# A change to a kernel

A Trainium2 kernel in Tile. Each change is traced through the code before it is run; then its result is given, and at the end why.

## The inputs

From the reference program:

~~~python
D_MODEL = 1024
BATCH = 1
SEQ = 1024
DEPTH = 1
GRID_W = 64
CTX_LEN = 256
D_MIX = D_MODEL
SSD_WIDTH = D_MIX // 2
SSD_HEADDIM = 64
SSD_HEADS = SSD_WIDTH // SSD_HEADDIM
SSD_GROUPS = 2
HEADS_PER_GROUP = SSD_HEADS // SSD_GROUPS
SSD_STATE = 128
SSD_CONV = 3
SSD_CHUNK = 128
XBC_WIDTH = SSD_WIDTH + 2 * SSD_GROUPS * SSD_STATE
FNET_WIDTH = D_MIX // 4
FNET_GROUPS = 4
FNET_GDIM = FNET_WIDTH // FNET_GROUPS
POOL_WINDOWS = (2, 4, 8, 16)
POOL_WIDTH = D_MIX // 4
POOL_GDIM = POOL_WIDTH // len(POOL_WINDOWS)
D_FF = 256 * ((8 * D_MODEL // 3 + 255) // 256)
FFN_CONV = 3
OFF_Z = 0
OFF_XBC = OFF_Z + SSD_WIDTH
OFF_DT = OFF_XBC + XBC_WIDTH
OFF_FNET = OFF_DT + 2 * SSD_HEADS
OFF_POOL = OFF_FNET + FNET_WIDTH
N_IN = OFF_POOL + POOL_WIDTH
ALPHA = (2.0 * DEPTH) ** 0.25
BETA = (8.0 * DEPTH) ** -0.25
EPS = 1e-6
kernel_name = "hybrid_ssd_fourier_pool_convffn_prefix"
~~~

The reference program's inputs, by name, type and shape:

~~~text
x: float32 [1, 1024, 1024]
c: float32 [1, 1024]
ctx: float32 [1, 256, 1024]
c_ctx: float32 [1024]
w_ada: float32 [1, 1024, 6144]
b_ada: float32 [1, 6144]
w_in: float32 [1, 1024, 2064]
ssd_conv_w: float32 [1, 3, 1024]
ssd_conv_b: float32 [1, 1024]
ssd_dt_bias: float32 [1, 2, 8]
ssd_a_log: float32 [1, 2, 8]
ssd_d: float32 [1, 8]
ssd_norm_w: float32 [1, 512]
fnet_w: float32 [1, 4, 64, 64]
pool_w: float32 [1, 4, 64, 64]
pool_scale: float32 [1, 256]
w_out: float32 [1, 1024, 1024]
ln1_g: float32 [1, 1024]
ln1_b: float32 [1, 1024]
ffn_w_up: float32 [1, 1024, 5632]
ffn_conv_w: float32 [1, 3, 3, 5632]
ffn_conv_b: float32 [1, 5632]
ffn_w_down: float32 [1, 2816, 1024]
ln2_g: float32 [1, 1024]
ln2_b: float32 [1, 1024]
~~~

## The kernel

This version passes the check below. Parts that the changes do not touch are left out, as marked.

~~~python
import math
from contextlib import ExitStack
import concourse.bass as bass
import concourse.tile as tile
from concourse import mybir
from concourse._compat import with_exitstack
F32 = mybir.dt.float32
F32R = mybir.dt.float32r
AF = mybir.ActivationFunctionType
ALU = mybir.AluOpType
PSUM = bass.MemoryType.PSUM
P = 128
D = 1024
T = 1024
NT = T // P
KD = D // P
NCTX = 256
DFF = 2816
NPAIR = DFF // P
ALPHA = 2.0 ** 0.25
EPS = 1e-6
def rev_ap(t, hi, n):
    a = t[:, hi : hi + 1]
    return bass.AP(a.tensor, a.offset, [list(a.ap[0]), [-1, n]])
# ... lines 25 to 30 left out
):
    nc = tc.nc
    V, S, G, TE = nc.vector, nc.scalar, nc.gpsimd, nc.tensor
# ... lines 34 to 36 left out
    cp = ctx.enter_context(tc.tile_pool(name="cp", bufs=1))
    hp = ctx.enter_context(tc.tile_pool(name="hp", bufs=1))
    psx = [None, None, None]
    def open_psum(na, nb):
        if psx[0] is not None:
            psx[0].close()
        psx[:] = ExitStack(), na, nb
        psx.append(psx[0].enter_context(tc.tile_pool(name=f"ps{na}", bufs=1, space=PSUM, reuse_waits="tile")))
    open_psum(3, 2)
    sm = ctx.enter_context(tc.tile_pool(name="sm", bufs=2))
    qp = ctx.enter_context(tc.tile_pool(name="qp", bufs=1))
    slx = ExitStack()
    sl = slx.enter_context(tc.tile_pool(name="sl", bufs=1))
    def psa(name):
        return psx[-1].tile([P, 1024], F32, tag="A", name=name, bufs=psx[1])
    def psb(name):
        return psx[-1].tile([P, 512], F32, tag="B", name=name, bufs=psx[2])
    def qt(tag, name, shape=(P, 1024), dt=F32):
        return qp.tile(list(shape), dt, tag=tag, name=name)
    rings = {"raw": ("wr0", "wr1"), "W": ("W0", "W1"), "EM": ("EM0", "EM1"), "wp": ("w0", "w1")}
    rings["EU"] = ("EM0", "q12", "EM1", "q13")
    turn = {}
    def ring(key, name, shape=(P, 1024), dt=F32):
        i = turn[key] = turn.get(key, -1) + 1
        return qt(rings[key][i % len(rings[key])], name, shape, dt)
    def half(tag, name, shape=(P, 512), dt=F32):
        return sl.tile(list(shape), dt, tag=tag, name=name, bufs=2)
    xr = {}
    def load_x(t):
        xr[t] = qt(f"q{t}", f"xr{t}")
        nc.sync.dma_start(xr[t], x[t * P : (t + 1) * P, :])
    load_x(0)
    ident = cp.tile([P, P], F32, name="ident")
    nc.sync.dma_start(ident, k_mat[:, 0, :])
    mat = sl.tile([P, 3, P], F32, name="mat")
# ... lines 72 to 76 left out
    for i, src in enumerate((c, c_ctx, ssd_conv_w, ssd_conv_b, ssd_norm_w, pool_scale, b_ada[:, 0:2048])):
# ... lines 78 to 88 left out
    col = cp.tile([P, 70], F32, name="col")
    V.tensor_copy(col, tp[:, :70])
    V.tensor_scalar(col[:, 62:70], col[:, 62:70], 1.0, None, op0=ALU.add)
    epsc = cp.tile([P, 1], F32, name="epsc")
    V.memset(epsc, EPS)
    sil = cp.tile([P, KD, 32], F32, tag="sil", name="sil")
# ... lines 95 to 97 left out
    def cw(tap, tl):
        return col[:, 16 + tap * 8 + tl : 17 + tap * 8 + tl]
    def cb(tl):
        return col[:, 40 + tl : 41 + tl]
    def htile(tag, name):
        return hp.tile([P, KD, 512], F32R, tag=tag, name=name)
    def newton(r, v, n, name):
        t = sm.tile([P, n], F32, tag=f"rt{n}", name=f"{name}_t")
        if n == 1:
            V.tensor_scalar(t, r, r, v, op0=ALU.mult, op1=ALU.mult)
            V.tensor_scalar(t, t, -0.5, 1.5, op0=ALU.mult, op1=ALU.add)
            q = sm.tile([P, n], F32, tag=f"rq{n}", name=f"{name}_q")
# ... lines 110 to 114 left out
        q = sm.tile([P, n], F32, tag=f"rq{n}", name=f"{name}_q")
        V.tensor_tensor(q, r, t, op=ALU.mult)
        return q
    def rstd(var, n, name, scale=1.0):
        v = sm.tile([P, n], F32, tag=f"rv{n}", name=f"{name}_v")
        V.tensor_scalar(v, var, scale, EPS, op0=ALU.mult, op1=ALU.add)
        s = sm.tile([P, n], F32, tag=f"rs{n}", name=f"{name}_s")
        S.activation(s, v, AF.Sqrt)
        r = sm.tile([P, n], F32, tag=f"rr{n}", name=f"{name}_r")
        V.reciprocal(r, s)
        return newton(r, v, n, name)
    def ln_stats(srcs, name):
        n = len(srcs)
        mv = sm.tile([P, n, 2], F32, tag=f"bmv{n}", name=f"{name}_mv")
        for i, src in enumerate(srcs):
            st = sm.tile([P, 2, 6], F32, tag="bst", name=f"{name}_st{i}")
# ... lines 131 to 134 left out
        nmr = sm.tile([P, n], F32, tag=f"nmr{n}", name=f"{name}_nmr")
# ... lines 136 to 139 left out
        return mv[:, :, 0], r, nmr
    def modulate(xns, c0, c1, sc, sh, hi, lo, tmps, lo_eng, name, via_act=False):
        n = len(xns)
        w, kk = n * P, 4 // n
# ... lines 144 to 165 left out
    def cycle(*items):
        st = [-1]
        def nxt():
            st[0] += 1
            return items[st[0] % len(items)]
        return nxt
    def split(raw, hi, lo, eng=None):
        S.activation(hi, raw, AF.Identity)
        return (eng or G).tensor_tensor(lo, raw, hi.bitcast(F32), op=ALU.subtract)
    ZW = 264
    def wraw(name):
        return ring("raw", name, [P, 4, ZW])
    wtags = cycle(("wh0", "wl0"), ("wh1", "wl1"))
    def wblock(c0, name, tags=None):
        raw = wraw(f"{name}_r")
        rv = raw[:].rearrange("p a b -> p (a b)")[:, 0:1024].rearrange("p (k n) -> p k n", n=P)
        nc.sync.dma_start(rv, w_in[:, c0 : c0 + P].rearrange("(k p) n -> p k n", p=P))
        th, tl = tags or wtags()
        wh, wl = qt(th, f"{name}_h", [P, KD, P], F32R), qt(tl, f"{name}_l", [P, KD, P], F32R)
        split(rv, wh[:], wl[:], V)
        return wh, wl
    def zload(j, q):
        raw = wraw(f"zb{j}{q}_r")
        rows = w_in[q * 512 : (q + 1) * 512, :].rearrange("(k p) n -> p k n", p=P)
        if j == 0:
            nc.sync.dma_start(raw[:, :, 0:16], rows[:, :, 1536:1552])
            nc.sync.dma_start(raw[:, :, 16:ZW], rows[:, :, 0:248])
        else:
            nc.sync.dma_start(raw, rows[:, :, 248:512])
        return raw
    def zsplit(j, q, raw, tags):
        wh, wl = qt(tags[0], f"zb{j}{q}_h", [P, 4, ZW], F32R), qt(tags[1], f"zb{j}{q}_l", [P, 4, ZW], F32R)
        split(raw[:], wh[:], wl[:], G if (j, q) == (1, 1) else V)
        return wh, wl
    wa = {}
    watag = cycle(*(f"q{i}" for i in range(8, 14)))
    def load_wa(qd):
        for kk in range(KD):
            if kk % 2 == 0:
                t = qt(watag(), f"wa{qd}{kk}", [P, 2, 2, 256])
            wa[qd, kk] = t[:, kk % 2]
            src = w_ada[kk * P : (kk + 1) * P, 0:2048].rearrange("p (s n) -> p s n", s=2)
            nc.sync.dma_start(wa[qd, kk], src[:, :, qd * 256 : qd * 256 + 256])
    zb = {}
    ztags = {(0, 0): ("wh0", "wl0"), (0, 1): ("wh1", "wl1"), (1, 0): ("X0", "X1"), (1, 1): ("X2", "X3")}
    def load_z(q):
        zr = [zload(j, q) for j in range(2)]
        for j in range(2):
            zb[j, q] = zsplit(j, q, zr[j], ztags[j, q])
# ... lines 215 to 227 left out
    ada1 = sl.tile([P, 2, 8, 2], F32, name="ada1")
# ... lines 229 to 244 left out
    def latents(gi, c0, c1):
        modulate([xr[4 * gi + i] for i in range(4)], c0, c1, lambda k: ada1[:, 1, k, 0:1], lambda k: ada1[:, 0, k, 0:1],
                 lambda a, b: hh[gi][:, a:b, :], lambda a, b: hl[gi][:, a:b, :], lambda: tmps()(), cycle(V), f"h{gi}")
    def norm(dst, src, mu, r, nmr, i, eng):
        if eng is S:
            S.activation(dst, src, AF.Identity, bias=nmr[:, i : i + 1], scale=r[:, i : i + 1])
        else:
            eng.tensor_scalar(dst, src, mu[:, i : i + 1], r[:, i : i + 1], op0=ALU.subtract, op1=ALU.mult)
# ... lines 253 to 255 left out
    def d3(name):
        return sl.tile([P, 10, 16], F32, name=name)
    dtr = sl.tile([P, 10, 16], F32, tag="dtr", name="dtr")
    zs = nc.dram_tensor("z_scratch", [T, 512], F32, kind="Internal").ap()
    def dt_perm(ap):
        return ap.rearrange("p (d g h) -> p d g h", d=2, g=2)
    def dt_out(tl):
        return dtr[:, tl, :].rearrange("p (g d h) -> p d g h", d=2, g=2)
    def zmm(pt, j, t, k, first, last):
        wh, wl = zb[j, k // 4]
        ah = hh[t // 4][:, k, (t % 4) * P : (t % 4 + 1) * P]
        al = hl[t // 4][:, k, (t % 4) * P : (t % 4 + 1) * P]
        for i, (a, b) in enumerate(((ah, wh), (ah, wl), (al, wh))):
            TE.matmul(pt[:, j * 512 : j * 512 + ZW], a, b[:, k % 4, :], start=first and i == 0, stop=last and i == 2)
    def z_out(t, pt):
        V.tensor_copy(dt_out(t), dt_perm(pt[:, 0:16]))
        zst = ring("EM", f"zst{t}", [P, 512])
        S.activation(zst[:, 0:248], pt[:, 16:ZW], AF.Silu)
        S.activation(zst[:, 248:512], pt[:, 512 : 512 + ZW], AF.Silu)
        nc.sync.dma_start(zs[t * P : (t + 1) * P, :], zst)
    ahead = [psa(f"pz{t}") for t in range(3)]
    def z_part(qd, ts):
        for t in ts:
            for j in range(2):
                for k in range(2 * qd, 2 * qd + 2):
                    zmm(ahead[t], j, t, k, k == 0, k == KD - 1)
# ... lines 282 to 295 left out
    def z_tile(t):
        pt = psa(f"pz{t}")
        for j in range(2):
            for k in range(KD):
                zmm(pt, j, t, k, k == 0, k == KD - 1)
        z_out(t, pt)
    z_tile(3)
    latents(1, 0, 8)
    adar = nc.dram_tensor("ada_scratch", [32, P], F32, kind="Internal").ap()
# ... lines 305 to 307 left out
    def ada_piece(i):
        j, kk, q = i // 16, (i % 16) // 2, i % 2
        o = 2048 + j * 2048 + q * 1024
        if i % 16 < 2:
            aacc[j, q] = qt(f"q{6 + q}", f"aacc{j}{q}")
            G.memset(aacc[j, q], 0.0)
            nc.sync.dma_start(aacc[j, q][0:1, :], b_ada[0:1, o : o + 1024])
        t = qt(ptags[i], f"wad{i}")
        nc.sync.dma_start(t, w_ada[kk * P : (kk + 1) * P, o : o + 1024])
        av = aacc[j, q][:]
        V.scalar_tensor_tensor(av, t, sil[:, kk, 0:1], av, op0=ALU.mult, op1=ALU.add)
    def ada_rows(j):
        assert npiece[0] >= 16 * (j + 1)
        pt = psb(f"pada{j}")
        arw = half("xw", f"arw{j}")
        for b in range(4):
            TE.matmul(pt[32 * b : 32 * b + 32, :], ones[:, 0:32], aacc[j, b // 2][:, (b % 2) * 512 : (b % 2) * 512 + 512],
                      start=True, stop=True)
        S.copy(arw, pt)
        for b in range(4):
            nc.sync.dma_start(adar[j * 16 + b * 4 : j * 16 + b * 4 + 4, :].rearrange("(o a) b -> o (a b)", o=1),
                              arw[32 * b : 32 * b + 1, :])
    npiece = [0]
    def pieces(n):
        for _ in range(n):
            if npiece[0] < 32:
                ada_piece(npiece[0])
                npiece[0] += 1
# ... lines 336 to 348 left out
    def proj_feat(w, pt, mids=()):
        mids = list(mids)
        wh, wl = w
        for k in range(KD):
            for i, (a, b) in enumerate(((wh, hh), (wh, hl), (wl, hh))):
                for q in range(2):
                    TE.matmul(pt[:, q * 512 : q * 512 + 512], a[:, k, :], b[q][:, k, :],
                              start=k == 0 and i == 0, stop=k == KD - 1 and i == 2)
            if k % 2 == 1 and mids:
                for f in mids.pop(0):
                    f()
    def proj_ctx(whk, wlk, pt):
        i = 0
        for k in range(KD):
            ch_, cl_ = hch[k // 4][:, k % 4, :], hcl[k // 4][:, k % 4, :]
            for a, b in ((whk(k), ch_), (whk(k), cl_), (wlk(k), ch_)):
                TE.matmul(pt[:, 0:NCTX], a, b, start=i == 0, stop=i == 23)
                i += 1
    def dt_ctx():
        pt = psb("pdtc")
        proj_ctx(lambda k: zb[0, k // 4][0][:, k % 4, 0:P], lambda k: zb[0, k // 4][1][:, k % 4, 0:P], pt)
        dct = half("xw", "dct", [P, NCTX])
        V.tensor_copy(dct[0:16, :], pt[0:16, 0:NCTX])
        return dct
    par = sl.tile([P, 40], F32, name="par")
# ... lines 374 to 377 left out
    pe = sl.tile([P, 2, 17], F32, name="pe")
    nc.sync.dma_start(pe, k_pool)
    parp = sl.tile([P, 32], F32, name="parp")
# ... lines 381 to 383 left out
    def b10(ap):
        return ap.unsqueeze(1).broadcast_to([P, 10, 16])
    dtv, etot, ecs, ncs, ldt = (d3(n) for n in ("dtv", "etot", "ecs", "ncs", "ldt"))
    nea = sl.tile([P, 16], F32, name="nea")
    wdec = sl.tile([P, 10, 16], F32, name="wdec")
    scr = nc.dram_tensor("cs_scratch", [P, P], F32, kind="Internal").ap()
    dts = {}
    def dsel(ap, d):
        return ap.rearrange("p (t d h) -> p t d h", d=2, h=4)[:, :, d, :]
    def dv(t, tl, d):
        return t[:, tl, :].rearrange("p (g d h) -> p g d h", g=2, d=2)[:, :, d, :]
# ... lines 395 to 420 left out
        S.activation(dt3, dt1, AF.Exp, scale=-1.0)
# ... lines 422 to 443 left out
    def decay_c():
        csf = dts["cs"].rearrange("p t n -> p (t n)")
        pt = psb("pcsT")
        TE.transpose(pt[:, 0:P], csf[:, 0:128], ident)
        csT = half("xw", "csT", [P, P])
        V.tensor_copy(csT, pt[:, 0:P])
        nc.sync.dma_start(scr, csT)
    blocks = [("B", 4), ("C", 6), ("B", 5), ("C", 7), ("x", 0), ("x", 1), ("x", 2), ("x", 3)]
    bT, cT, btok, xtok = [None] * 2, [None] * 2, [None] * 2, [None] * 4
    btc = sl.tile([P, 2, 256], F32, name="btc")
    xtc = [None]
    def xch(ch):
        return xtok[ch // 2][:, ch % 2, :]
    def conv1d(pt, n, tl, acc):
        S.activation(acc[:, 0:n], pt[:, 0:n], AF.Identity, bias=cb(tl), scale=cw(1, tl))
        V.scalar_tensor_tensor(acc[:, 1:n], pt[:, 0 : n - 1], cw(0, tl), acc[:, 1:n], op0=ALU.mult, op1=ALU.add)
        V.scalar_tensor_tensor(acc[:, 0 : n - 1], pt[:, 1:n], cw(2, tl), acc[:, 0 : n - 1], op0=ALU.mult, op1=ALU.add)
        S.activation(acc[:, 0:n], acc[:, 0:n], AF.Silu)
# ... lines 462 to 502 left out
    ms = nc.dram_tensor("m_scratch", [NT, P, 1024], F32, kind="Internal").ap()
    later = mybir.dt.uint32
    skip = sl.tile([P, NT, 8], F32, name="skip")
    below = sl.tile([P, P], F32, name="below")
    V.tensor_tensor(below, ones, tri_f, op=ALU.subtract)
    junk = sl.tile([P, P], F32, name="junk")
    def chunk_pre(ch, g):
# ... lines 510 to 512 left out
        gt = sl.tile([P, P], F32, tag="gt", name=f"gt{ch}{g}", bufs=2)
        V.tensor_copy(gt, pg[:, 0:P])
        gd = sm.tile([P, 1], F32, tag="gd", name=f"gd{ch}{g}")
# ... lines 516 to 520 left out
        E, U = eu[:, 0], eu[:, 1]
# ... lines 522 to 536 left out
    def pre(n):
        return [lambda a=pres.pop(0): chunk_pre(*a) for _ in range(min(n, len(pres)))]
    dct = [None]
    def dtc():
        dct[0] = dt_ctx()
# ... lines 542 to 557 left out
    ss = nc.dram_tensor("s_scratch", [NT, P, 2, 512], F32, kind="Internal").ap()
    def xweight(eng, src, tl, d, name):
        xw = half("xw", name, [P, 2, 256])
        eng.tensor_tensor(xw[:].rearrange("p g (h q) -> p g h q", q=64),
                          src.rearrange("p (g h q) -> p g h q", g=2, q=64),
                          dv(wdec, tl, d).unsqueeze(3).broadcast_to([P, 2, 4, 64]), op=ALU.mult)
        return xw
    stag = [cycle("q6", "q7"), cycle("q12", "q13")]
    state = [None, None]
    def init_state(d):
        pt = psb(f"pinit{d}")
        xw = [xweight(V if j else G, xtc[0][:, j, :], 8 + j, d, f"xwc{d}{j}") for j in range(2)]
        for g in range(2):
            for j in range(2):
                TE.matmul(pt[:, g * 256 : g * 256 + 256], btc[:, j, g * P : g * P + P], xw[j][:, g, :],
                          start=j == 0, stop=j == 1)
        state[d] = qt(stag[d](), f"st{d}_0", [P, 2, 256])
        S.copy(state[d], pt[:].rearrange("p (g n) -> p g n", g=2))
        nc.sync.dma_start(ss[7 * d][:, d, :], state[d][:].rearrange("p g n -> p (g n)"))
# ... lines 577 to 582 left out
        dst, src = qt(stag[d](), f"st{d}_{n + 1}", [P, 2, 256]), state[d]
# ... lines 584 to 589 left out
    def steps(n):
        return [lambda: state_step(n, 0), lambda: state_step(n, 1)]
    PQW = [None]
    def four_weights():
        pq = qt("q15", "PQW", [P, 768])
        G.memset(pq, 0.0)
        PQ = pq[:, 0:512].rearrange("p (j q n) -> p j q n", j=2, q=2)
# ... lines 597 to 614 left out
    def four_fold(j, f, tag):
# ... lines 616 to 625 left out
        for a, src, op in ((0, fe, ALU.add), (1, fe, ALU.subtract), (2, fo, ALU.subtract), (3, fo, ALU.add)):
# ... lines 627 to 631 left out
        ex = sm.tile([P, 4], F32, tag="fex", name=f"fex{j}")
# ... lines 633 to 638 left out
    def four_chan(j, f4t, ex):
        PQ = PQW[0][0]
# ... lines 641 to 649 left out
        yx = sm.tile([P, 3], F32, tag="fyx", name=f"fyx{j}")
# ... lines 651 to 655 left out
        py = psa(f"py{j}")
# ... lines 657 to 665 left out
        def strided(ap, first, step, n):
            a = ap[:, first : first + 1]
            return bass.AP(a.tensor, a.offset, [list(a.ap[0]), [step, n]])
# ... lines 669 to 679 left out
    W = T + 32
    def proj_p(j, w, mids):
        pt = psa(f"pp{j}")
        proj_feat(w, pt, mids)
        t = qt(f"q{8 + j}", f"pT{j}", [P, W])
        G.memset(t[:, 0:16], 0.0)
        G.memset(t[:, T + 16 : W], 0.0)
        S.copy(t[:, 16 : T + 16], pt)
        return t
    def pool_sums(j, p):
        def wt(name):
            return ring("W", f"{name}_{j}", [P, W])
        s2, s4 = wt("s2"), wt("s4")
# ... lines 693 to 706 left out
    def pool_res(j, p):
        for hf in range(2):
            r = slice(hf * 64, hf * 64 + 64)
            s = psums[j][hf]
            V.scalar_tensor_tensor(p[r, 24 : T + 8], s[r, 24 : T + 8], pe[r, j, 16:17], p[r, 24 : T + 8],
                                   op0=ALU.mult, op1=ALU.subtract)
            for a, b in ((16, 0), (T + 8, 8)):
                V.tensor_tensor(s[r, a : a + 8], s[r, a : a + 8], pe[r, j, b : b + 8], op=ALU.mult)
                V.tensor_tensor(p[r, a : a + 8], s[r, a : a + 8], p[r, a : a + 8], op=ALU.subtract)
    def pool_mix(j, p):
        pool_res(j, p)
        pw = PQW[0][1]
        pts = [psb(f"ppool{j}{q}") for q in range(2)]
        for q in range(2):
            TE.matmul(pts[q], pw[:, j, :], p[:, 16 + q * 512 : 528 + q * 512], start=True, stop=True)
        for q in range(2):
            S.activation(p[:, q * 512 : q * 512 + 512], pts[q], AF.Identity, scale=col[:, 52 + j : 53 + j])
# ... lines 724 to 728 left out
    def chunk_load(ch):
        M = ring("EM", f"M{ch}", [P, 8, P])
        nc.sync.dma_start(M[:].rearrange("p a b -> p (a b)"), ms[ch])
        st = ring("S", f"S{ch}", [P, 2, 512])
        nc.sync.dma_start(st, ss[ch])
        zz = half("bc", f"z{ch}")
        nc.sync.dma_start(zz, zs[ch * P : (ch + 1) * P, :])
        loads[ch] = M, st, zz
    rings["S"] = ("q10", "q11")
    rings["t1"] = ("q4",)
    def chunk_y(ch):
        l = slice(ch * P, ch * P + P)
        xt = xch(ch)
        M, st, zz = loads[ch]
        y = half("xw", f"y{ch}")
        G.tensor_tensor(y[:].rearrange("p (h q) -> p h q", q=64), xt.rearrange("p (h q) -> p h q", q=64),
                        skip[:, ch, :].unsqueeze(2).broadcast_to([P, 8, 64]), op=ALU.mult)
        t1 = ring("t1", f"t1_{ch}", [P, 2, 2, 256])
# ... lines 747 to 754 left out
        for i in range(8):
            TE.matmul(pd[:, i * 64 : i * 64 + 64], M[:, i, :], xt[:, i * 64 : i * 64 + 64], start=True, stop=True)
        for g in range(2):
            V.tensor_tensor(t1[:, g].rearrange("p d (h q) -> p (d h) q", q=64),
# ... lines 759 to 765 left out
        ssq = sm.tile([P, 2], F32, tag="ss", name=f"ss{ch}")
# ... lines 767 to 769 left out
        r = sm.tile([P, 2], F32, tag="sr", name=f"sr{ch}")
        S.activation(r, ssq, AF.Ln, bias=epsc, scale=1.0 / 256.0)
        S.activation(r, r, AF.Exp, scale=-0.5)
        return ch, y, yv, ssq, r
    def chunk_norm(ch, y, yv, ssq, r):
        v = sm.tile([P, 2], F32, tag="sv", name=f"sv{ch}")
        V.tensor_scalar(v, ssq, 1.0 / 256.0, EPS, op0=ALU.mult, op1=ALU.add)
        r = newton(r, v, 2, f"ssn{ch}")
        V.tensor_tensor(yv, yv, r.unsqueeze(2).broadcast_to([P, 2, 256]), op=ALU.mult)
    def chunk_out(ch, y, *_):
        py = psb(f"pyt{ch}")
        for k in range(4):
            TE.transpose(py[:, k * P : k * P + P], y[:, k * P : k * P + P], ident)
        if yT[ch // 2] is None:
            yT[ch // 2] = qt(ytag[ch // 2], f"yT{ch // 2}", [P, 4, 256])
        for k in range(4):
            S.activation(yT[ch // 2][:, k, (ch % 2) * P : (ch % 2) * P + P], py[:, k * P : k * P + P], AF.Identity,
                         scale=col[:, 48 + k : 49 + k])
    def Y(i):
        def f():
            if i > 0:
                chunk_norm(*lastc[0])
            if i < NT:
                cur = chunk_y(order[i])
            if i > 0:
                chunk_out(*lastc[0])
            if i < NT:
                lastc[0] = cur
            if i + 2 < NT:
                chunk_load(order[i + 2])
        return f
    KO = (0, 1, 2, 3, 4, 6, 5, 7)
    wotag = [("wh0", "wl0"), ("wh1", "wl1"), ("X2", "X3"), ("q6", "q15"), ("q14", "q1"), ("q0", "q12"), ("q8", "q9"),
             ("W0", "W1")]
    wo, g1b = {}, [None]
    def wo_prep(i):
        if i == 0:
            g1b[0] = qt("q5", "g1b")
            nc.sync.dma_start(g1b[0], adar[0:8, :].rearrange("a b -> (a b)").partition_broadcast(P))
        k = KO[i]
        raw = ring("raw", f"wor{k}")
        nc.sync.dma_start(raw, w_out[k * P : (k + 1) * P, :])
        (G if i % 2 else V).tensor_tensor(raw, raw, g1b[0], op=ALU.mult)
        wo[k] = qt(wotag[i][0], f"woh{k}", dt=F32R), qt(wotag[i][1], f"wol{k}", dt=F32R)
        split(raw[:], wo[k][0][:], wo[k][1][:], V if i % 2 else G)
    yh, yl = [None, None], [None, None]
    leng = cycle(G, V)
    def yhl():
        if yh[0] is None:
            for q in range(2):
                yh[q], yl[q] = htile(f"H{q}", f"yh{q}"), htile(f"H{2 + q}", f"yl{q}")
    def y_split(*prs):
        yhl()
        for pr in prs:
            q, s = pr // 2, slice((pr % 2) * 256, (pr % 2) * 256 + 256)
            split(yT[pr][:], yh[q][:, 0:4, s], yl[q][:, 0:4, s], leng())
    def fp_split(*js):
        yhl()
        for j in js:
            yy = (f0[0], f1[0], p0, p1)[j]
            for q in (1, 0):
                split(yy[:, q * 512 : q * 512 + 512], yh[q][:, 4 + j, :], yl[q][:, 4 + j, :], leng())
    xatag = ("X0", "EM0", "q7", "q13", "q3", "q2", "q4", "q5")
    xa = [None] * NT
    def out_mm(pt, t, k, first, last):
        q = t // 4
        a = yh[q][:, k, (t % 4) * P : (t % 4 + 1) * P]
        b = yl[q][:, k, (t % 4) * P : (t % 4 + 1) * P]
        for i, (u, v) in enumerate(((a, wo[k][0]), (a, wo[k][1]), (b, wo[k][0]))):
            for nb in range(2):
                TE.matmul(pt[:, nb * 512 : nb * 512 + 512], u, v[:, nb * 512 : nb * 512 + 512],
                          start=first and i == 0, stop=last and i == 2)
    def out_tiles(ts, mids={}):
        pts = [psa(f"pout{t}") for t in ts]
        for i, k in enumerate(KO):
            for f in mids.get(i, ()):
                f()
            for t, pt in zip(ts, pts):
                out_mm(pt, t, k, i == 0, i == KD - 1)
        for t, pt in zip(ts, pts):
            xa[t] = qt(xatag[t], f"xa{t}")
            nc.sync.dma_start(xa[t], x[t * P : (t + 1) * P, :])
            V.scalar_tensor_tensor(xa[t], xa[t], ALPHA, pt, op0=ALU.mult, op1=ALU.add)
# ... lines 853 to 892 left out
    post = ctx.enter_context(tc.tile_pool(name="post", bufs=1, reuse_waits="tile"))
    lng = qt("EM1", "ln1g")
    nc.sync.dma_start(lng, ln1_g[0].partition_broadcast(P))
    lnb = post.tile([P, D], F32, tag="p1", name="ln1b")
    nc.sync.dma_start(lnb, ln1_b[0].partition_broadcast(P))
    a2r = post.tile([16, P], F32, tag="p2", name="a2r")
    nc.sync.dma_start(a2r, adar[8:24, :])
    xd = nc.dram_tensor("x_scratch", [T, D], F32, kind="Internal").ap()
    xnc = cycle(lambda n: qt("q10", n), lambda n: qt("q11", n), lambda n: post.tile([P, D], F32, tag="p0", name=n))
    def post1(t):
        st = ln_stats([xa[t]], f"pn1_{t}")
        V.scalar_tensor_tensor(xa[t], xa[t], st[0], lng, op0=ALU.subtract, op1=ALU.mult)
        V.scalar_tensor_tensor(xa[t], xa[t], st[1], lnb, op0=ALU.mult, op1=ALU.add)
        nc.sync.dma_start(xd[t * P : (t + 1) * P, :], xa[t])
        st = ln_stats([xa[t]], f"ln2_{t}")
        xn = xnc()(f"xn{t}")
        norm(xn, xa[t], *st, 0, V if t < 2 else S)
        return xn
    h2h, h2l = [None, None], [None, None]
    rings["ht2"] = ("wr0", "wr1")
    httmp = cycle(lambda: qt("X1", "h2t", [P, 512]), lambda: post.tile([P, 512], F32, tag="p3", name="h2t"))
    ht4 = cycle(*[lambda g=g: qt(g, "h2t", [P, 512]) for g in ("wr0", "wr1", "X1")], lambda: post.tile([P, 512], F32, tag="p3", name="h2t"))
    def post2(ts, xns):
        q = ts[0] // 4
        if h2h[q] is None:
            h2h[q], h2l[q] = htile(f"H{q}", f"h2h{q}"), htile(f"H{2 + q}", f"h2l{q}")
        o = (min(ts) % 4) * P
        xs = [xn for _, xn in sorted(zip(ts, xns), key=lambda a: a[0])]
        modulate(xs, 0, 8, lambda k: ada2[:, 8 + k : 9 + k], lambda k: ada2[:, k : k + 1],
                 lambda a, b: h2h[q][:, a:b, o : o + 2 * P], lambda a, b: h2l[q][:, a:b, o : o + 2 * P],
                 lambda: (ht4 if ts[0] > 4 else httmp)()(),
                 cycle(G) if ts[0] > 1 else cycle(G, V), f"h2_{ts[0]}", 2 if ts[0] == 1 else 1)
# ... lines 925 to 927 left out
    ada2 = cp.tile([P, 16], F32, name="ada2")
# ... lines 929 to 934 left out
    post2((7, 6), n76)
    n32 = post1(3), post1(2)
    post2((5, 4), n54)
    out_tiles((1,))
    n1 = post1(1)
    out_tiles((0,))
    KS, PS = 3, 5
    KD0 = KD - 2 * KS
    K2, K1 = KD0, KD - KS
    chan = [(n // 2) + (n % 2) * NPAIR for n in range(2 * NPAIR)]
    utags = cycle(("wh0", "wl0"), ("wh1", "wl1"))
    anchor = [None]
    def up_raw(ct):
        raw = ring("ht2", f"wur{ct}", [P, KD, P])
        nc.sync.dma_start(raw, w_up[:, ct * P : (ct + 1) * P].rearrange("(k p) n -> p k n", p=P))
        return raw
    def up_split(ct, raw):
        th, tl = utags()
        wh, wl = qt(th, f"wuh{ct}", [P, KD, P], F32R), qt(tl, f"wul{ct}", [P, KD, P], F32R)
        anchor[0] = split(raw[:], wh[:], wl[:])
        return wh, wl
    def up_weights(n):
        return up_split(chan[n], up_raw(chan[n]))
    cvtag = cycle("p0", "p1", "p2")
    def cvt(name, shape=(P, T)):
        return post.tile(list(shape), F32, tag=cvtag(), name=name)
    ffc = cp.tile([P, 440], F32, tag="sil", name="ffc")
    ffr = post.tile([110, 4, P], F32, tag="p2", name="ffr")
    cwv = ffn_conv_w[0].rearrange("a b (i n) -> (a b i) n", n=P)
    for j in range(3):
        nc.sync.dma_start(ffr[:, j, :], cwv[j * 110 : j * 110 + 110, :])
    nc.sync.dma_start(ffr[0:66, 3, :], cwv[330:396, :])
    nc.sync.dma_start(ffr[66:110, 3, :], ffn_conv_b[0].rearrange("(i n) -> i n", n=P))
    taps = [(dy, dx) for dy in (-1, 0, 1) for dx in (-1, 0, 1) if (dy, dx) != (0, 0)]
    units = []
    seen = set()
    def down_unit(u):
        group, t, nb = u
        xt = post.tile([P, 512], F32, tag="xt", name=f"xt{group[0][0]}_{t}_{nb}", bufs=3)
        xs = xd[t * P : (t + 1) * P, nb * 512 : nb * 512 + 512]
        nc.sync.dma_start(xt, xs)
        pt = psb(f"pdn{group[0][0]}_{t}_{nb}")
        n = 3 * len(group)
        i = 0
        for _, gh, gl, wd in group:
            a, b = gh[:, t * P : (t + 1) * P], gl[:, t * P : (t + 1) * P]
            for u_, v_ in ((a, 0), (a, 1), (b, 0)):
                TE.matmul(pt, u_, wd[nb][:, v_, :], start=i == 0, stop=i == n - 1)
                i += 1
        if (t, nb) in seen:
            V.tensor_tensor(xt, xt, pt, op=ALU.add)
        else:
            V.scalar_tensor_tensor(xt, xt, ALPHA, pt, op0=ALU.mult, op1=ALU.add)
            seen.add((t, nb))
        nc.sync.dma_start(xs, xt)
    lastv = [None]
    def conv2d(pt, ct, rows, acc=None):
        before = lastv[0] if acc is None else None
        if acc is None:
            acc = cvt(f"cv2_{ct}")
        pv = pt[:].rearrange("p (r w) -> p r w", w=64)
        av = acc[:].rearrange("p (r w) -> p r w", w=64)
        for a, b in rows:
            S.activation(acc[:, a * 64 : b * 64], pt[:, a * 64 : b * 64], AF.Identity, bias=ffc[:, 396 + ct : 397 + ct],
                         scale=ffc[:, 176 + ct : 177 + ct])
            for i, (dy, dx) in enumerate(taps):
                w = (dy + 1) * 3 + dx + 1
                r0, r1 = max(a, -dy), min(b, 16 - max(0, dy))
                c0, c1 = max(0, -dx), 64 - max(0, dx)
                dst = av[:, r0:r1, c0:c1]
                with tc.issue_after(before.ins) if before and i == 0 else ExitStack():
                    last = V.scalar_tensor_tensor(dst, pv[:, r0 + dy : r1 + dy, c0 + dx : c1 + dx],
                                                  ffc[:, w * 44 + ct : w * 44 + ct + 1], dst, op0=ALU.mult, op1=ALU.add)
        lastv[0] = last
        return acc
    def up_half(pt, w, q):
        for k in range(KD):
            for j, (a, b) in enumerate(((w[0], h2h), (w[0], h2l), (w[1], h2h))):
                TE.matmul(pt[:, q * 512 : q * 512 + 512], a[:, k, :], b[q][:, k, :],
                          start=k == 0 and j == 0, stop=k == KD - 1 and j == 2)
    def slot():
        if units:
            down_unit(units.pop(0))
    wu = {0: up_weights(0), 1: up_weights(1)}
    n0 = post1(0)
# ... lines 1020 to 1022 left out
    ctx.enter_context(psx[0])
    utags = cycle(("q6", "q15"), ("wh0", "wl0"), ("wh1", "wl1"))
    wu[2] = up_weights(2)
    first = [psa(f"pu_{n}") for n in range(3)]
# ... lines 1027 to 1034 left out
    post2((1, 0), (n1, n0))
    begun = conv2d(first[0], chan[0], [(9, 16)])
    g2b = post.tile([P, D], F32, tag="p3", name="g2b")
    nc.sync.dma_start(g2b, adar[24:32, :].rearrange("a b -> (a b)").partition_broadcast(P))
    utags = cycle(("wh0", "wl0"), ("wh1", "wl1"))
    TTAG = iter(("q0", "q1", "q8", "q9", "q12", "q14", "q2", "q3", "q4"))
    Tt = [[qt(next(TTAG), f"T{j}_{k}", [P, 2, 512], F32R) for k in range(KS)] for j in (1, 2, 3)]
    t4r = [qt("q13", "t4r0", [P, 2, 512]), qt("EM0", "t4r1", [P, 512])]
    eng = cycle(V)
    def t4raw(k):
        return t4r[0][:, k, :] if k < 2 else t4r[1][:]
    def combine(k):
        ta, b22 = qt("q5", f"ta{k}", [P, 2, 512]), qt("q7", f"tb{k}", [P, 512])
        def whole(dst, q, kt):
            eng().tensor_tensor(dst, h2h[q][:, kt, :].bitcast(F32), h2l[q][:, kt, :].bitcast(F32), op=ALU.add)
        b11, b12, b21 = ta[:, 0, :], ta[:, 1, :], t4raw(k)
        whole(b11, 0, K1 + k)
        whole(b12, 1, K1 + k)
        whole(b22, 1, K2 + k)
        whole(b21, 0, K2 + k)
        eng().tensor_tensor(b11, b12, b11, op=ALU.subtract)
        eng().tensor_tensor(b12, b22, b12, op=ALU.subtract)
        eng().tensor_tensor(b22, b22, b11, op=ALU.subtract)
        eng().tensor_tensor(b21, b21, b22, op=ALU.subtract)
        for j, src in ((0, b11), (1, b22), (2, b12)):
            split(src, Tt[j][k][:, 0, :], Tt[j][k][:, 1, :], eng())
    def last_t4():
        for k in range(KS):
            split(t4raw(k), h2h[1][:, K1 + k, :], h2l[1][:, K1 + k, :], eng())
    STAG = ("q5", "q7", "q13", "EM0")
    vw, gw, sw, raws = {}, {}, {}, {}
    def pair_raw(i):
        raws[i] = up_raw(chan[2 * i]), up_raw(chan[2 * i + 1])
    def pair_value(i):
        vw[i] = up_split(chan[2 * i], raws[i][0])
    def split_s(i, j, src):
        split(src, sw[i][j][:, 0], sw[i][j][:, 1])
    def pair_sums(i):
        v, g = raws[i]
        sw[i] = {j: qt(STAG[j - 1], f"S{j}_{i}", [P, 2, KS, P], F32R) for j in range(1, 5)}
        a11, a12, a21, a22 = v[:, K1 : K1 + KS, :], v[:, K2 : K2 + KS, :], g[:, K1 : K1 + KS, :], g[:, K2 : K2 + KS, :]
        G.tensor_tensor(a21, a21, a22, op=ALU.add)
        G.tensor_tensor(a11, a21, a11, op=ALU.subtract)
        split_s(i, 2, a11)
        split_s(i, 1, a21)
        G.tensor_tensor(a12, a12, a11, op=ALU.subtract)
        split_s(i, 4, a12)
        G.tensor_tensor(a11, a22, a11, op=ALU.subtract)
        split_s(i, 3, a11)
    def pair_gate(i):
        n = KD - KS
        wh, wl = qt("X0", f"gwh{i}", [P, n, P], F32R), qt("EM1", f"gwl{i}", [P, n, P], F32R)
        g = raws.pop(i)[1]
        split(g[:, 0:n, :], wh[:], wl[:])
        gw[i] = wh, wl
    def mm(dst, a, b, start=False):
        n = len(a)
        for k in range(n):
            for j, (u, w) in enumerate(((0, 0), (0, 1), (1, 0))):
                TE.matmul(dst, a[k][u], b[k][w], start=start and k == 0 and j == 0, stop=k == n - 1 and j == 2,
                          skip_group_check=True)
    def wk(w, k0, n=KS):
        return [(w[0][:, k, :], w[1][:, k, :]) for k in range(k0, k0 + n)]
    def sk(i, j):
        return [(sw[i][j][:, 0, k, :], sw[i][j][:, 1, k, :]) for k in range(KS)]
    def hk(q, k0, n=KS):
        return [(h2h[q][:, k, :], h2l[q][:, k, :]) for k in range(k0, k0 + n)]
    def tk(j):
        return [(t[:, 0, :], t[:, 1, :]) for t in Tt[j - 1]]
    pv, pq = {}, {}
    def first_product(i):
        pv[i] = psa(f"pu{chan[2 * i]}")
        X, Z = pv[i][:, 0:512], pv[i][:, 512:1024]
        mm(X, wk(vw[i], K1), hk(0, K1), True)
        S.copy(Z, X)
    def pair(i, mid):
        if i not in pv:
            first_product(i)
        X, Z = pv[i][:, 0:512], pv[i][:, 512:1024]
        mm(X, wk(vw[i], K2), hk(0, K2))
        slot()
        mm(Z, sk(i, 2), tk(2))
        pq[i] = psa(f"pu{chan[2 * i + 1]}")
        Y, W_ = pq[i][:, 0:512], pq[i][:, 512:1024]
        S.copy(Y, Z)
        mm(X, wk(vw[i], 0, KD0), hk(0, 0, KD0))
        slot()
        p7 = psb(f"p7_{i}")
        mm(p7, sk(i, 3), tk(3), True)
        s7 = post.tile([P, 512], F32, tag="s7", name=f"s7_{i}")
        S.copy(s7, p7)
        slot()
        mm(Z, sk(i, 1), tk(1))
        seed = S.copy(W_, Z)
        with tc.issue_after(seed.ins):
            down_split()
        slot()
        if i + 1 < NPAIR:
            pair_value(i + 1)
        mm(Y, wk(gw[i], K2), hk(1, K1))
        mm(Z, sk(i, 4), hk(1, K2))
        if i + 1 < NPAIR:
            pair_sums(i + 1)
        mm(Z, wk(vw[i], 0, KD0), hk(1, 0, KD0))
        slot()
        acc_v = conv2d(pv[i], chan[2 * i], [(0, 16)])
        mid()
        if i + 1 < NPAIR:
            first_product(i + 1)
        slot()
        mm(Y, wk(gw[i], 0, KD0), hk(0, 0, KD0))
        slot()
        mm(W_, wk(gw[i], 0, KD0), hk(1, 0, KD0))
        if i + 1 < NPAIR:
            pair_gate(i + 1)
        slot()
        pqv = pq[i][:].rearrange("p (a n) -> p a n", a=2)
        V.tensor_tensor(pqv, pqv, s7.unsqueeze(1).broadcast_to([P, 2, 512]), op=ALU.add)
        return acc_v
    gtags = [("X1", "X2"), ("X3", "q6"), ("q10", "q11")]
    WDT = ("q15", "W0", "W1", None)
    wdn = [0]
    gates, wds = {}, {}
    half_done = []
    def down_raw(i, nb, tag=0):
        s = slice(nb * 512, nb * 512 + 512)
        raw = post.tile([P, 512], F32, tag="wdr", name=f"wdr{i}_{nb}", bufs=2)
        nc.sync.dma_start(raw, w_down[i * P : (i + 1) * P, s])
        G.tensor_tensor(raw, raw, g2b[:, s], op=ALU.mult)
        half_done.append((i, nb, tag, raw))
    def down_split():
        for i, nb, tag, raw in half_done:
            if tag == 0:
                tag = WDT[wdn[0] % 4]
                wdn[0] += 1
            name = f"wd{i}_{nb}"
            wd = qt(tag, name, [P, 2, 512], F32R) if tag else post.tile([P, 2, 512], F32R, tag="wd3", name=name)
            split(raw, wd[:, 0, :], wd[:, 1, :])
            wds.setdefault(i, {})[nb] = wd
        half_done.clear()
    def down_weights(i, nb, tag=0):
        down_raw(i, nb, tag)
        down_split()
    def gated(i, acc_v, acc, parts=2, tags=None):
        tg = tags or gtags[i % 3]
        gh, gl = qt(tg[0], f"gh{i}", dt=F32R), qt(tg[1], f"gl{i}", dt=F32R)
        for h in range(parts):
            s = slice(h * T // parts, (h + 1) * T // parts)
            S.activation(acc[:, s], acc[:, s], AF.Gelu_apprx_tanh)
            G.tensor_tensor(acc[:, s], acc[:, s], acc_v[:, s], op=ALU.mult)
            split(acc[:, s], gh[:, s], gl[:, s])
        gates[i] = gh, gl
    LASTG = NPAIR - 4
    accs_ = {}
    def between(i):
        j = i - 1
        if j < 0:
            return
        gated(j, *accs_.pop(j))
        if j < LASTG:
            if j % 2 == 1:
                grp = [(m, *gates[m], wds[m]) for m in (j - 1, j)]
                units.extend((grp, t, nb) for nb in range(2) for t in range(NT))
                for m in (j - 1, j):
                    down_raw(m, 1)
            else:
                for m in (j, j + 1):
                    down_raw(m, 0)
        else:
            for m in {LASTG: (0,), LASTG + 1: (1,)}.get(j, ()):
                down_raw(LASTG, m)
                down_raw(LASTG + 1, m)
    for i in range(NPAIR):
        if i < PS:
            for n in (2 * i, 2 * i + 1):
                if n > 1 and n + 1 < 2 * PS:
                    wu[n + 1] = up_weights(n + 1)
                if n == 2 * PS - 1:
                    pair_raw(PS)
                    pair_value(PS)
                ct = chan[n]
                w = wu.pop(n)
                if n < 3:
                    pt = first[n]
                    up_half(pt, w, 0)
                else:
                    pt = psa(f"pu{ct}")
                    for k in range(KD):
                        for j, (a, b) in enumerate(((w[0], h2h), (w[0], h2l), (w[1], h2h))):
                            for q in range(2):
                                TE.matmul(pt[:, q * 512 : q * 512 + 512], a[:, k, :], b[q][:, k, :],
                                          start=k == 0 and j == 0, stop=k == KD - 1 and j == 2)
                        if k % 2 == 1:
                            slot()
                acc = conv2d(pt, ct, [(0, 9)], begun) if n == 0 else conv2d(pt, ct, [(0, 16)])
                if n % 2 == 0:
                    acc_v = acc
            down_split()
            between(i)
            if 0 < i <= KS:
                with tc.issue_after(lastv[0].ins):
                    combine(i - 1)
            if i == PS - 1:
                last_t4()
                pair_sums(PS)
                pair_gate(PS)
        else:
            if i + 1 < NPAIR:
                pair_raw(i + 1)
            acc_v = pair(i, lambda: between(i))
            acc = conv2d(pq[i], chan[2 * i + 1], [(0, 16)] if i < NPAIR - 1 else [(0, 8), (8, 16)])
        accs_[i] = acc_v, acc
    lng, lnb = ring("ht2", "ln2g"), ring("ht2", "ln2b")
    nc.sync.dma_start(lng, ln2_g[0].partition_broadcast(P))
    nc.sync.dma_start(lnb, ln2_b[0].partition_broadcast(P))
    for u in units:
        down_unit(u)
    for t, tag in enumerate(STAG + ("X0", "EM1", "q4", "wh0")):
        xa[t] = qt(tag, f"xl{t}")
        nc.sync.dma_start(xa[t], xd[t * P : (t + 1) * P, :])
    down_split()
    LT = iter(("q0", "q1", "q8", "q9"))
    for m in range(LASTG + 2, NPAIR):
        for nb in range(2):
            down_weights(m, nb, next(LT))
    gated(NPAIR - 1, *accs_.pop(NPAIR - 1), tags=("q12", "q14"))
    group = [(m, *gates[m], wds[m]) for m in range(LASTG, NPAIR)]
    NG = len(group)
    accs = {}
    def last_mm(t, a, b):
        for nb in range(2):
            s = slice(nb * 512, nb * 512 + 512)
            for m in range(a, b):
                _, gh, gl, wd = group[m]
                u, v = gh[:, t * P : (t + 1) * P], gl[:, t * P : (t + 1) * P]
                for i, (u_, v_) in enumerate(((u, 0), (u, 1), (v, 0))):
                    TE.matmul(accs[t][nb], u_, wd[nb][:, v_, :], start=t < NHALF and m == 0 and i == 0,
                              stop=m == NG - 1 and i == 2, skip_group_check=t >= NHALF)
    def last_acc(t, one):
        if one:
            pt = psa(f"pl{t}")
            accs[t] = pt[:, 0:512], pt[:, 512:1024], pt
        else:
            accs[t] = psb(f"pl{t}0"), psb(f"pl{t}1"), None
        if t >= NHALF:
            for p_, s in parts_of(t):
                S.copy(p_, xa[t][:, s])
    def parts_of(t, halves=False):
        if accs[t][2] is None or halves:
            return [(accs[t][nb], slice(nb * 512, nb * 512 + 512)) for nb in range(2)]
        return [(accs[t][2], slice(0, D))]
    NHALF = 4
    def post_sum(t):
        for p_, s in parts_of(t):
            V.tensor_tensor(xa[t][:, s], xa[t][:, s], p_, op=ALU.add)
    def post_early(t):
        z = xa[t]
        sc = cvt(f"lnsc{t}")
        acc2 = sm.tile([P, 2], F32, tag="lnacc", name=f"lnacc{t}")
        S.activation(sc, z, AF.Identity, accum_out=acc2[:, 0:1])
        nmu = sm.tile([P, 1], F32, tag="nmu", name=f"nmu{t}")
        V.tensor_scalar(nmu, acc2[:, 0:1], -1.0 / D, None, op0=ALU.mult)
        S.activation(sc, z, AF.Square, bias=nmu, accum_out=acc2[:, 1:2])
        r = rstd(acc2[:, 1:2], 1, f"pn2_{t}", scale=1.0 / D)
        nmr = sm.tile([P, 1], F32, tag="nmr1", name=f"nmr{t}")
        V.tensor_scalar(nmr, nmu, r, None, op0=ALU.mult)
        S.activation(z, z, AF.Identity, bias=nmr, scale=r)
        G.tensor_tensor(z, z, lng, op=ALU.mult)
        G.tensor_tensor(z, z, lnb, op=ALU.add)
        nc.sync.dma_start(out[0, t * P : (t + 1) * P, :], z)
    def post_late(t):
        z = xa[t]
        mv = sm.tile([P, 2], F32, tag="bmv1", name=f"pn2_{t}_mv")
        st = sm.tile([P, 2, 6], F32, tag="bst", name=f"pn2_{t}_st")
        for nb in range(2):
            V.bn_stats(st[:, nb, :], accs[t][nb])
        V.bn_aggr(mv, st)
        r = rstd(mv[:, 1:2], 1, f"pn2_{t}")
        for p_, s in parts_of(t, t == NT - 1):
            V.scalar_tensor_tensor(p_, p_, mv[:, 0:1], lng[:, s], op0=ALU.subtract, op1=ALU.mult)
            V.scalar_tensor_tensor(xa[t][:, s], p_, r, lnb[:, s], op0=ALU.mult, op1=ALU.add)
            nc.sync.dma_start(out[0, t * P : (t + 1) * P, s], xa[t][:, s])
# ... lines 1317 to 1360 left out
_INS = ["x", "c", "ctx", "c_ctx", "w_ada", "b_ada", "w_in", "ssd_conv_w", "ssd_conv_b", "ssd_dt_bias", "ssd_a_log",
        "ssd_d", "ssd_norm_w", "fnet_w", "pool_w", "pool_scale", "w_out", "ln1_g", "ln1_b", "ffn_w_up", "ffn_conv_w",
        "ffn_conv_b", "ffn_w_down", "ln2_g", "ln2_b"]
_CONSTS = ["k_mat", "k_dft", "k_c64", "k_pool"]
_OUTS = [((1, T, D), "float32")]
def kernel(**inputs):
# ... lines 1367 to 1374 left out
    for name in _INS + _CONSTS:
        a = _np.ascontiguousarray(cst[name] if name in cst else inputs[name])
        arrays[f"in_{name}_dram"] = a
        args.append(nc.dram_tensor(f"in_{name}_dram", a.shape, _mybir.dt.from_np(a.dtype), kind="ExternalInput").ap())
    for i, (shape, dtype) in enumerate(_OUTS):
        dt = _mybir.dt.from_np(_np.dtype(dtype))
        args.append(nc.dram_tensor(f"out_{i}_dram", shape, dt, kind="ExternalOutput").ap())
# ... lines 1382 to 1387 left out
~~~

## The check

Each version is built for the chip and then run in the instruction-level simulator with its race detector on. The run must end, and the outputs must be finite and agree with the reference within bounds. A version can fail by a data race, a semaphore race, a deadlock, NaN or inf, wrong values, a read of memory that it has not written, or a refusal by the build. The simulator fills memory that was never written with NaN and refuses most reads of bytes that still belong to an earlier tile. Tile gives a tile its slot at its first write; tiles of one tag take their slots in the order in which the code first writes them, while other ready work may be reordered; a deadlock over slots is found when the kernel is built. The race detector takes semaphore waits and drains, with what follows from them, as order. Queue order serves between TensorE's matmuls and transposes, except in the row-tile case below; on another engine it does not order a compute instruction's write after an earlier compute instruction's read, whatever the distance. It also counts as data races, when nothing orders them, two engines on one PSUM bank and 32-partition quadrant, reads included; two matmuls from different row tiles of one tiling mode into one bank and quadrant; and two Pool instructions in which different Q7 cores both read or both write the same 16 partitions, the cores being counted from each operand's start partition. A wait on an engine's compute instruction covers its earlier compute instructions. Most reads of SBUF or PSUM bytes last written under another tensor's name are refused, padding included.

## Change 1, to the kernel above

~~~diff
--- before.py
+++ after.py
@@ -938,7 +938,7 @@
     out_tiles((1,))
     n1 = post1(1)
     out_tiles((0,))
-    KS, PS = 3, 5
+    KS, PS, TS = 3, 7, 3
     KD0 = KD - 2 * KS
     K2, K1 = KD0, KD - KS
     chan = [(n // 2) + (n % 2) * NPAIR for n in range(2 * NPAIR)]
@@ -968,11 +968,20 @@
     taps = [(dy, dx) for dy in (-1, 0, 1) for dx in (-1, 0, 1) if (dy, dx) != (0, 0)]
     units = []
     seen = set()
+    loaded = {}
+    def down_load(u):
+        group, t, nb = u
+        key = group[0][0], t, nb
+        if key not in loaded:
+            loaded[key] = post.tile([P, 512], F32, tag="xt", name=f"xt{group[0][0]}_{t}_{nb}", bufs=5)
+            nc.sync.dma_start(loaded[key], xd[t * P : (t + 1) * P, nb * 512 : nb * 512 + 512])
+        return loaded[key]
     def down_unit(u):
         group, t, nb = u
-        xt = post.tile([P, 512], F32, tag="xt", name=f"xt{group[0][0]}_{t}_{nb}", bufs=3)
+        xt = down_load(u)
+        for v in units[:3]:
+            down_load(v)
         xs = xd[t * P : (t + 1) * P, nb * 512 : nb * 512 + 512]
-        nc.sync.dma_start(xt, xs)
         pt = psb(f"pdn{group[0][0]}_{t}_{nb}")
         n = 3 * len(group)
         i = 0
@@ -1039,12 +1048,12 @@
     utags = cycle(("wh0", "wl0"), ("wh1", "wl1"))
     TTAG = iter(("q0", "q1", "q8", "q9", "q12", "q14", "q2", "q3", "q4"))
     Tt = [[qt(next(TTAG), f"T{j}_{k}", [P, 2, 512], F32R) for k in range(KS)] for j in (1, 2, 3)]
-    t4r = [qt("q13", "t4r0", [P, 2, 512]), qt("EM0", "t4r1", [P, 512])]
+    t4r, tb = qt("q13", "t4r", [P, 2, 512]), qt("q7", "tb", [P, 2, 512])
     eng = cycle(V)
     def t4raw(k):
-        return t4r[0][:, k, :] if k < 2 else t4r[1][:]
+        return t4r[:, k, :] if k < 2 else tb[:, 1, :]
     def combine(k):
-        ta, b22 = qt("q5", f"ta{k}", [P, 2, 512]), qt("q7", f"tb{k}", [P, 512])
+        ta, b22 = qt("q5", f"ta{k}", [P, 2, 512]), tb[:, 0, :]
         def whole(dst, q, kt):
             eng().tensor_tensor(dst, h2h[q][:, kt, :].bitcast(F32), h2l[q][:, kt, :].bitcast(F32), op=ALU.add)
         b11, b12, b21 = ta[:, 0, :], ta[:, 1, :], t4raw(k)
@@ -1061,30 +1070,34 @@
     def last_t4():
         for k in range(KS):
             split(t4raw(k), h2h[1][:, K1 + k, :], h2l[1][:, K1 + k, :], eng())
-    STAG = ("q5", "q7", "q13", "EM0")
+    STAG = ("q5", "q7", "q13")
     vw, gw, sw, raws = {}, {}, {}, {}
-    def pair_raw(i):
-        raws[i] = up_raw(chan[2 * i]), up_raw(chan[2 * i + 1])
+    def pair_raw(i, j):
+        raws.setdefault(i, [None, None])[j] = up_raw(chan[2 * i + j])
     def pair_value(i):
         vw[i] = up_split(chan[2 * i], raws[i][0])
-    def split_s(i, j, src):
-        split(src, sw[i][j][:, 0], sw[i][j][:, 1])
+    def gsplit(src, hi, lo):
+        G.tensor_scalar(hi, src, 1.0, None, op0=ALU.mult)
+        G.tensor_tensor(lo, src, hi.bitcast(F32), op=ALU.subtract)
     def pair_sums(i):
         v, g = raws[i]
-        sw[i] = {j: qt(STAG[j - 1], f"S{j}_{i}", [P, 2, KS, P], F32R) for j in range(1, 5)}
+        s1, s2, s3 = [qt(tag, f"S{j}_{i}", [P, 8, P], F32R) for j, tag in enumerate(STAG)]
+        sw[i] = {j: [(t[:, k, :], t[:, 3 + k, :]) for k in range(KS)] for j, t in ((1, s1), (2, s2), (3, s3))}
+        sw[i][4] = [(s1[:, 6, :], s3[:, 6, :]), (s1[:, 7, :], s3[:, 7, :]), (s2[:, 6, :], s2[:, 7, :])]
         a11, a12, a21, a22 = v[:, K1 : K1 + KS, :], v[:, K2 : K2 + KS, :], g[:, K1 : K1 + KS, :], g[:, K2 : K2 + KS, :]
         G.tensor_tensor(a21, a21, a22, op=ALU.add)
         G.tensor_tensor(a11, a21, a11, op=ALU.subtract)
-        split_s(i, 2, a11)
-        split_s(i, 1, a21)
+        gsplit(a11, s2[:, 0:3, :], s2[:, 3:6, :])
+        gsplit(a21, s1[:, 0:3, :], s1[:, 3:6, :])
         G.tensor_tensor(a12, a12, a11, op=ALU.subtract)
-        split_s(i, 4, a12)
+        gsplit(a12[:, 0:2, :], s1[:, 6:8, :], s3[:, 6:8, :])
+        gsplit(a12[:, 2:3, :], s2[:, 6:7, :], s2[:, 7:8, :])
         G.tensor_tensor(a11, a22, a11, op=ALU.subtract)
-        split_s(i, 3, a11)
+        gsplit(a11, s3[:, 0:3, :], s3[:, 3:6, :])
     def pair_gate(i):
         n = KD - KS
         wh, wl = qt("X0", f"gwh{i}", [P, n, P], F32R), qt("EM1", f"gwl{i}", [P, n, P], F32R)
-        g = raws.pop(i)[1]
+        g = raws[i][1]
         split(g[:, 0:n, :], wh[:], wl[:])
         gw[i] = wh, wl
     def mm(dst, a, b, start=False):
@@ -1096,7 +1109,7 @@
     def wk(w, k0, n=KS):
         return [(w[0][:, k, :], w[1][:, k, :]) for k in range(k0, k0 + n)]
     def sk(i, j):
-        return [(sw[i][j][:, 0, k, :], sw[i][j][:, 1, k, :]) for k in range(KS)]
+        return sw[i][j]
     def hk(q, k0, n=KS):
         return [(h2h[q][:, k, :], h2l[q][:, k, :]) for k in range(k0, k0 + n)]
     def tk(j):
@@ -1108,51 +1121,55 @@
         mm(X, wk(vw[i], K1), hk(0, K1), True)
         S.copy(Z, X)
     def pair(i, mid):
+        more = i + 1 < NPAIR
         if i not in pv:
             first_product(i)
         X, Z = pv[i][:, 0:512], pv[i][:, 512:1024]
         mm(X, wk(vw[i], K2), hk(0, K2))
+        mm(X, wk(vw[i], 0, KD0), hk(0, 0, KD0))
         slot()
         mm(Z, sk(i, 2), tk(2))
         pq[i] = psa(f"pu{chan[2 * i + 1]}")
         Y, W_ = pq[i][:, 0:512], pq[i][:, 512:1024]
         S.copy(Y, Z)
-        mm(X, wk(vw[i], 0, KD0), hk(0, 0, KD0))
         slot()
         p7 = psb(f"p7_{i}")
         mm(p7, sk(i, 3), tk(3), True)
         s7 = post.tile([P, 512], F32, tag="s7", name=f"s7_{i}")
         S.copy(s7, p7)
+        if more:
+            pair_value(i + 1)
         slot()
         mm(Z, sk(i, 1), tk(1))
         seed = S.copy(W_, Z)
         with tc.issue_after(seed.ins):
             down_split()
+        mid()
         slot()
-        if i + 1 < NPAIR:
-            pair_value(i + 1)
         mm(Y, wk(gw[i], K2), hk(1, K1))
+        slot()
         mm(Z, sk(i, 4), hk(1, K2))
-        if i + 1 < NPAIR:
-            pair_sums(i + 1)
         mm(Z, wk(vw[i], 0, KD0), hk(1, 0, KD0))
         slot()
         acc_v = conv2d(pv[i], chan[2 * i], [(0, 16)])
-        mid()
-        if i + 1 < NPAIR:
+        if more:
+            pair_sums(i + 1)
+            if i + 2 < NPAIR:
+                pair_raw(i + 2, 0)
             first_product(i + 1)
         slot()
         mm(Y, wk(gw[i], 0, KD0), hk(0, 0, KD0))
         slot()
         mm(W_, wk(gw[i], 0, KD0), hk(1, 0, KD0))
-        if i + 1 < NPAIR:
+        if more:
             pair_gate(i + 1)
-        slot()
+            if i + 2 < NPAIR:
+                pair_raw(i + 2, 1)
         pqv = pq[i][:].rearrange("p (a n) -> p a n", a=2)
         V.tensor_tensor(pqv, pqv, s7.unsqueeze(1).broadcast_to([P, 2, 512]), op=ALU.add)
         return acc_v
     gtags = [("X1", "X2"), ("X3", "q6"), ("q10", "q11")]
-    WDT = ("q15", "W0", "W1", None)
+    WDT = ("q15", "W0", "W1", "EM0")
     wdn = [0]
     gates, wds = {}, {}
     half_done = []
@@ -1210,7 +1227,8 @@
                 if n > 1 and n + 1 < 2 * PS:
                     wu[n + 1] = up_weights(n + 1)
                 if n == 2 * PS - 1:
-                    pair_raw(PS)
+                    pair_raw(PS, 0)
+                    pair_raw(PS, 1)
                     pair_value(PS)
                 ct = chan[n]
                 w = wu.pop(n)
@@ -1231,16 +1249,16 @@
                     acc_v = acc
             down_split()
             between(i)
-            if 0 < i <= KS:
+            if TS <= i < TS + KS:
                 with tc.issue_after(lastv[0].ins):
-                    combine(i - 1)
+                    combine(i - TS)
             if i == PS - 1:
                 last_t4()
                 pair_sums(PS)
+                pair_raw(PS + 1, 0)
                 pair_gate(PS)
+                pair_raw(PS + 1, 1)
         else:
-            if i + 1 < NPAIR:
-                pair_raw(i + 1)
             acc_v = pair(i, lambda: between(i))
             acc = conv2d(pq[i], chan[2 * i + 1], [(0, 16)] if i < NPAIR - 1 else [(0, 8), (8, 16)])
         accs_[i] = acc_v, acc
@@ -1249,7 +1267,7 @@
     nc.sync.dma_start(lnb, ln2_b[0].partition_broadcast(P))
     for u in units:
         down_unit(u)
-    for t, tag in enumerate(STAG + ("X0", "EM1", "q4", "wh0")):
+    for t, tag in enumerate(STAG + ("q2", "X0", "EM1", "q4", "wh0")):
         xa[t] = qt(tag, f"xl{t}")
         nc.sync.dma_start(xa[t], xd[t * P : (t + 1) * P, :])
     down_split()
~~~

### Trace

1. Hunks.
- `PS` goes from 5 to 7 and `TS = 3` is added.
- `down_load` prefetches `xt` tiles. Tag `xt` goes from 3 to 5 buffers.
- `t4r` and `tb` become one whole tile each, on q13 and q7. EM0 is dropped from both the raws and `STAG`.
- The four S pairs are packed into three `[P,8,P]` tiles. Their splits move to Pool (`gsplit`).
- `pair_raw` loads one half at a time, two pairs ahead. `raws.pop` is gone.
- `pair`: the X product over KD0, `pair_value`, `mid()`, `pair_sums` and the slots move.
- `WDT` takes EM0 in place of the `post` tag `wd3`.
- `combine` runs at i = 3, 4, 5. The final `xl` tags gain q2.

2. Space. `xt` grows by two 2 KiB buffers, 4096 bytes per partition. `wd3` was `[P,2,512]` at 4 bytes, 4096 bytes, and its only use was `None` in `WDT`. The `post` sum is unchanged. An S tile is 8*128*4 = 4096 bytes, the size of a q tag. `tb` is 4096 bytes on q7. Closed.

3. Can a prefetch read `xd` before the sum of the previous group is stored? A group has 16 units, nb outer and t inner. `slot()` pops first, so `units[:3]` are the next three. Unit 14 of a group prefetches unit 1 of the next, (0,0); the store for (0,0) was issued 13 units earlier in the code. The dependence on `xd` is therefore in the right direction. At most four `xt` tiles are open (current plus three) against five buffers. In the tail loop `units` is not popped, so `units[:3]` stays fixed; `key not in loaded` prevents a second load, and later units load themselves. The key holds the group's first index, so groups do not collide.

4. Are the down weights there when a unit asks for them? Each direct channel from n = 3 gives 4 slots. `between(2)` queues group (0,1). i = 3 consumes its nb 0 units, the `down_split` at the end of i = 3 makes nb 1, and i = 4 consumes those. `between(4)` queues (2,3), spent in i = 5 and 6. `between(6)` queues (4,5). Pair 7 has 8 slots, all nb 0, and its `down_split` after slot 3 makes nb 1. Pair 8 slots 1 to 3 take units 9 to 11. Its `down_split` makes (6,0) and (7,0), and `between(8)` then finds `wds[6]`, `wds[7]` and `gates[7]`. Closed.

5. Slots of the down weights. Splits come two at a time, so nb 0 lands on q15 and W0, nb 1 on W1 and EM0. Pair 9 writes (6,1),(7,1) over (4,1),(5,1), whose last units are slots 4 to 8 of pair 8. Pair 10 writes (8,0),(9,0) over (6,0),(7,0), spent in pair 9. At the end pair 20 splits (18,0),(19,0) and pair 21 splits (18,1),(19,1); group (16,17) is spent in pairs 19 and 20. `down_raw` leaves two tiles in `wdr`, which has two buffers, and `down_split` precedes `mid()`. EM0's earlier holder `xa[1]` ends with `post1(1)`. Closed.

6. Gate tags. `gated(7)` at the middle of pair 8 wants `gtags[1]`, held by `gates[4]`, while five units of (4,5) are still to come in the code. Is that a deadlock? The write of gh7 must wait for units 12 to 16. Those need their `xt`, a B bank, `wds` from pair 7 and gates 4 and 5; none needs gh7. Of p0..p2, acc_v(8) takes the third tag, held before by acc(6) and freed by `gated(6)`; gh6's slot held `gates[3]`, spent in i = 6. Of pair 8's convs only acc(8) waits on `gated(7)`, and its conv stands after all these units. The wait is on ready work, with no cycle. The lag of five stays constant: gated(9) in pair 10 waits on the last five units of (6,7) likewise.

7. The weight ring. Order is 7v, 7g, 8v, 8g on two alternating tags. `pair_raw(8,0)` follows `pair_value(7)` and `pair_sums(7)`; `pair_raw(8,1)` follows `pair_gate(7)`. In pair i, `pair_raw(i+2,0)` comes after `pair_sums(i+1)` and `pair_raw(i+2,1)` after `pair_gate(i+1)`. `pair_sums` overwrites v[2:8] and g[5:8] in place; `pair_value(i+1)` now stands earlier, and `pair_gate` reads only g[0:5]. Pair 19 loads 21, and pair 20's guard 22 < 22 stops. Value weights: `vw[i+1]` takes the other `utags` set while `vw[i]` lives. Closed.

8. S packing. Blocks 0..2 are high and 3..5 low in each tile. S4 high parts k = 0, 1 are s1[6:8] with low s3[6:8], and k = 2 is s2[6], s2[7]. `sw[i][4]` lists exactly these; all 24 blocks are written before `mm`. `pair_sums(i+1)` comes after `mm(Z, sk(i, 4), ...)`, the last reader of the old tiles.

9. `gsplit` on Pool: SBUF only, one tensor input and an immediate for `tensor_scalar`, with a float32r output such as Pool already writes for `lo`. Is high rounded? If the write converts, high plus low equals src as before. The Trainium skill does not say how a float32r write rounds. `lo` subtracts what was stored, so a converting write keeps the split exact. The remaining doubt is small. All operands start at partition 0, so each Q7 core keeps its own partitions, and Pool-to-Pool semaphores come from the tile dependencies.

10. PSUM. Z, Y and W_ rest on seeded data with start=False. The skill's PSUM page says such a matmul adds only where the bit is set. Fourteen full-width direct channels run first over the three A slots, both banks each, and later start=True writes span 512 columns, so no column stays clear. Y is still copied after S2's product, W_ after S1's.

11. `combine` runs at i = 3, 4, 5 and `last_t4` at i = 6, after all direct matmuls. `tb[:,1]` is written only by `combine(2)`, and `tb[:,0]` is a scratch half; both stay under one name until `last_t4` reads `tb[:,1]`. q7 and q13 pass to S tiles only afterwards. `issue_after(lastv[0].ins)` orders V behind an earlier conv, no loop.

12. Tail. Three `STAG` tags plus five give eight `xl` tiles. q2 held T3_0, last read by the p7 product of pair 21. EM0 keeps wd19_1 and is in neither list. q0, q1, q8, q9 and q12, q14 held T1 and T2, finished by then.

13. Forecast: no fault found. The riskiest spot is `gated` claiming tags still used by five queued units; it closes because those units need nothing from it. Rounding by Pool's `tensor_scalar` and the left-out lines carry the residual risk.

Verdict before the run: it passes the check (chance of passing: 83 in 100).

### Result

The version passed the check.

## Why change 1 passed

A near version deadlocked:

~~~text
DeadlockException: Deadlock detected!
Tile xl3_9616 (needed by I-9617, InstDMACopy from kernel.py::1272) is waiting for a slot of tag 'EM0' of pool 'qp' (bufs=1); all of that tag's slots are held by wd19_1_9527.
Tile pl7_9843 (needed by I-9844, InstTensorCopy from kernel.py::1299) is waiting for a slot of tag 'A' of pool 'ps3' (bufs=3); all of that tag's slots are held by pl3_9700, pl4_9744, pl5_9776.
Tile pn2_6_mv_9978 (needed by I-9982, InstBNStatsAggregate from kernel.py::1329) is waiting for a slot of tag 'bmv1' of pool 'sm' (bufs=2); all of that tag's slots are held by pn2_4_mv_9892, pn2_5_mv_9935.
[cut]
~~~

From that version to this one:

~~~diff
--- before.py
+++ after.py
@@ -1268,5 +1268,5 @@
     for u in units:
         down_unit(u)
-    for t, tag in enumerate(STAG + ("EM0", "X0", "EM1", "q4", "wh0")):
+    for t, tag in enumerate(STAG + ("q2", "X0", "EM1", "q4", "wh0")):
         xa[t] = qt(tag, f"xl{t}")
         nc.sync.dma_start(xa[t], xd[t * P : (t + 1) * P, :])
~~~

The easiest place to break was the slot of each final `xl` tile. `WDT = ("q15", "W0", "W1", "EM0")` moves the fourth down weight into EM0. Splits come in pairs, so `wd19_1` lands there. It belongs to the last group, 18 to 21, so `last_mm` reads it for every t up to 7.

The near version also put `xl3` on EM0. Its message says that `xl3` waits for EM0, held by `wd19_1`, and that `pl7` waits for tag A, held by `pl3`, `pl4` and `pl5`. The code completes the cycle: `post_sum(3)` needs `xa[3]` before `pl3` is free, `pl7` needs an A slot, and `wd19_1` is free only after the products into `pl7`. The `bmv1` wait is likely a consequence further down.

The version that passes takes `("q2", "X0", "EM1", "q4", "wh0")` after the three `STAG` tags. By the order of `TTAG`, q2 held `T3_0`, whose last reader is `mm(p7, sk(i, 3), tk(3), True)` of pair 21, which needs no `xl` tile. The passing kernel before the change did use EM0 for `xl3`; there its fourth weight went to the `post` tag `wd3` and EM0 held an S tile, so nothing in the tail held it. The rule is Tile's slot rule, as the check and the message give it.

The trace in hindsight. The forecast was right. Step 12 decided it: "EM0 keeps wd19_1 and is in neither list", with q2's `T3_0` finished in pair 21. Step 5 supplied the placement of nb 1 on W1 and EM0. Recounted: 8 slots per pair, five units of (4,5) left at `gated(7)`, 24 S blocks, eight `xl` tags, and 4096 bytes added against 4096 removed.

Step 13 named `gated` as the riskiest spot; the near run shows the tail tag was where a version broke. The pass settles, for the simulator, the queued gates and the float32r write by Pool that step 9 left open. Pool's rounding on the chip is not run.

To carry over. When a weight tile moves to another tag of a one-buffer pool, list every later tile on that tag. Check that none is needed, even through a PSUM slot, before the weight's last reader can run.
